# A change to a kernel

A Trainium2 kernel in Tile. Each change is traced through the code before it is run; then its result is given, and at the end why.

## The inputs

From the reference program:

~~~python
D_MODEL = 1024
BATCH = 1
SEQ = 512
DEPTH = 2
GLA_HEADS = 4
GLA_DK = 64
GLA_DV = 128
GLA_RANK = 16
GLA_TAU = 16.0
GLA_CHUNK = 64
DIFF_HEADS = 4
DIFF_DH = 64
DIFF_DV = 2 * DIFF_DH
Q_BLOCK = 128
REL_BUCKETS = 32
REL_MAX_DIST = 128
N_GROUPS = 4
EXPERTS_PER_GROUP = 8
N_EXPERTS = N_GROUPS * EXPERTS_PER_GROUP
TOP_K = 2
D_EXPERT = D_MODEL // 2
RMS_EPS = 1e-6
GLA_QK_W = GLA_HEADS * GLA_DK
GLA_V_W = GLA_HEADS * GLA_DV
DIFF_QK_W = DIFF_HEADS * 2 * DIFF_DH
DIFF_V_W = DIFF_HEADS * DIFF_DV
IN_SPLITS = (GLA_QK_W, GLA_QK_W, GLA_V_W, GLA_V_W, GLA_RANK, GLA_RANK,
             DIFF_QK_W, DIFF_QK_W, DIFF_V_W, D_MODEL, D_MODEL)
D_IN = GLA_QK_W * 2 + GLA_V_W * 2 + GLA_RANK * 2 + DIFF_QK_W * 2 + DIFF_V_W + D_MODEL * 2
kernel_name = 'hybrid_gla_diffattn_hmoe_encoder'
_drawn_inputs = setup_inputs
def setup_inputs(seed: int = 0) -> dict:
    key = jax.random.key(seed)
    ks = jax.random.split(key, 26)
    nrm = lambda k, shape, s: jax.random.normal(k, shape, jnp.float32) * s
    gain = lambda k, shape: 1.0 + 0.05 * jax.random.normal(k, shape, jnp.float32)
    D = D_MODEL
    return {
        'x': nrm(ks[0], (BATCH, SEQ, D), 1.0),
        'c': nrm(ks[1], (BATCH, D), 1.0),
        'w_ada': nrm(ks[2], (DEPTH, D, 6 * D), 0.5 * D ** -0.5),
        'b_ada': nrm(ks[3], (DEPTH, 6 * D), 0.01),
        'norm1_g': gain(ks[4], (DEPTH, D)),
        'norm2_g': gain(ks[5], (DEPTH, D)),
        'w_in': nrm(ks[6], (DEPTH, D, D_IN), D ** -0.5),
        'gla_w_up': nrm(ks[7], (DEPTH, 2, GLA_RANK, GLA_QK_W), GLA_RANK ** -0.5),
        'gla_b_up': nrm(ks[8], (DEPTH, 2, GLA_QK_W), 0.1),
        'gla_norm_g': gain(ks[9], (DEPTH, GLA_DV)),
        'diff_qnorm_g': gain(ks[10], (DEPTH, DIFF_DH)),
        'diff_knorm_g': gain(ks[11], (DEPTH, DIFF_DH)),
        'diff_lambda': nrm(ks[12], (DEPTH, 4, DIFF_DH), 0.1),
        'diff_subnorm_g': gain(ks[13], (DEPTH, DIFF_DV)),
        'rel_bias': nrm(ks[14], (REL_BUCKETS, DIFF_HEADS), 0.5),
        'w_branch_a': nrm(ks[15], (DEPTH, GLA_V_W, D), GLA_V_W ** -0.5),
        'w_branch_b': nrm(ks[16], (DEPTH, DIFF_V_W, D), DIFF_V_W ** -0.5),
        'w_out': nrm(ks[17], (DEPTH, D, D), D ** -0.5),
        'w_router_group': nrm(ks[18], (DEPTH, D, N_GROUPS), D ** -0.5),
        'b_router_group': nrm(ks[19], (DEPTH, N_GROUPS), 0.01),
        'w_router_expert': nrm(ks[20], (DEPTH, D, N_EXPERTS), D ** -0.5),
        'b_router_expert': nrm(ks[21], (DEPTH, N_EXPERTS), 0.01),
        'w_expert_in': nrm(ks[22], (DEPTH, N_EXPERTS, D, 2 * D_EXPERT), D ** -0.5),
        'w_expert_out': nrm(ks[23], (DEPTH, N_EXPERTS, D_EXPERT, D), D_EXPERT ** -0.5),
    }
def setup_inputs(seed=0):
    import zlib
    import numpy as np
    out = dict(_drawn_inputs(seed))
    spreads = {}
    factors = {'b_ada': 3.212,
     'gla_b_up': 5.709,
     'gla_norm_g': 4.387,
     'diff_qnorm_g': 8.0,
     'diff_knorm_g': 8.0,
     'diff_lambda': 5.984,
     'diff_subnorm_g': 4.096,
     'rel_bias': 2.711,
     'b_router_group': 8.0,
     'b_router_expert': 6.913}
    for name, (base, spread) in spreads.items():
        noise = np.random.default_rng([zlib.crc32(name.encode()), seed]).standard_normal(out[name].shape)
        drawn = base * np.exp(spread * noise) if base else spread * noise
        out[name] = __import__('jax').numpy.asarray(drawn.astype(out[name].dtype))
    for name, factor in factors.items():
        out[name] = (out[name] * factor).astype(out[name].dtype)
    return out
~~~

## The kernel

This version passes the check below. Parts that the changes do not touch are left out, as marked.

~~~python
import math
from contextlib import ExitStack
import concourse.bass as bass
import concourse.tile as tile
from concourse import mybir
from concourse.bass import ds
F32 = mybir.dt.float32
F32R = mybir.dt.float32r
BF16 = mybir.dt.bfloat16
I32 = mybir.dt.int32
U8 = mybir.dt.uint8
AF = mybir.ActivationFunctionType
ALU = mybir.AluOpType
AX = mybir.AxisListType
PSUM = bass.MemoryType.PSUM
DRAM = bass.MemoryType.DRAM
P = 128
D = 1024
S = 512
NT = S // P
KT = D // P
H = 4
NE = 32
CAP = 64
NSP = 16
NFIX = 4
NWIDE = 2
NPL = NE + NWIDE
# ... lines 29 to 34 left out
def build(tc, x_in, c_in, w_ada, b_ada, norm1_g, norm2_g, w_in, gla_w_up, gla_b_up, gla_norm_g,
          diff_qnorm_g, diff_knorm_g, diff_lambda, diff_subnorm_g, rel_bias,
          w_branch_a, w_branch_b, w_out, w_rg, b_rg, w_re, b_re, w1, w2, out, depth=2, dbg=None):
    nc = tc.nc
    top = ExitStack()
    def pool(name, side=None, space=None, bufs=1):
# ... lines 41 to 43 left out
        if space is not None:
# ... lines 45 to 48 left out
    wp = top.enter_context(pool("wp"))
    ps_m = top.enter_context(pool("ps_m", space=PSUM))
    ps_s = top.enter_context(pool("ps_s", space=PSUM))
    dr = top.enter_context(pool("dr", space=DRAM))
# ... lines 53 to 55 left out
    def s_bank(name):
        return ps_s.tile([P, 512], F32, tag="s", name=name, bufs=4)
    def const(shape, dt, name):
        return cp.tile(shape, dt, name=name, tag=name)
    ident = const([P, P], F32, "ident")
    nc.gpsimd.memset(ident, 0.0)
    nc.gpsimd.affine_select(ident, ident, pattern=[[-1, P]], compare_op=ALU.not_equal, fill=1.0,
# ... lines 63 to 74 left out
    for k, (step, chan, op) in enumerate([(1, -1, ALU.is_ge), (-1, 1, ALU.is_ge),
                                          (-1, 1, ALU.is_gt), (1, -1, ALU.is_gt)]):
        nc.gpsimd.affine_select(tri[:, k, :], tri[:, k, :], pattern=[[step, P]], compare_op=op, fill=0.0,
# ... lines 78 to 89 left out
    before = const([P, P], BF16, "before")
# ... lines 91 to 93 left out
    nc.gpsimd.affine_select(before, before, pattern=[[1, P]], compare_op=ALU.is_gt, fill=0.0,
                            base=0, channel_multiplier=-1)
    ip_cm = pool("ip")
    ip = ip_cm.__enter__()
    def iota(shape, name, pattern, base=0, chan=0):
        ti = ip.tile([P, 512], I32, tag="iota_i", name=f"{name}_i", bufs=2)
# ... lines 100 to 109 left out
    exp_no = slot_no[:, 0:NE]
    slot_1 = slot_no[:, 1:65]
    caps = iota([8], "caps", [[CAP, 8]], base=CAP)
    unit_no = slot_no[:, 0:NSP]
    pair_no = iota([8], "pair_no", [[2, 8]])
    tie = iota([NE], "tie", [[-1, NE]], base=NE - 1)
    nc.vector.tensor_scalar(tie[:, 0:NFIX], tie[:, 0:NFIX], float(1 << 20), None, op0=ALU.add)
    place = const([P, NPL], F32, "place")
    nc.vector.tensor_copy(place[:, 0:NFIX], exp_no[:, 0:NFIX])
    pv_ = place[:, NFIX:NFIX + 4 * NWIDE].rearrange("p (g c) -> p g c", c=4)
    for c_ in range(2):
# ... lines 121 to 126 stand in the diff
        rb = bp.tile([P, H * 32], F32, tag="acc", name="rb", bufs=2)
        nc.sync.dma_start(rb, rel_bias.rearrange("(o b) h -> o (b h)", o=1).broadcast_to([P, H * 32]))
        rb = rb.rearrange("p (b h) -> p h b", h=H)
        halves = []
        for half in range(2):
            F = wp.tile([P, H, 512], F32, tag="w", name=f"F{half}", bufs=NW)
            o = 512 * half - 511
            for (lo, b), (hi, _) in zip(BUCKETS[:-1], BUCKETS[1:]):
                lo, hi = max(lo, o), min(hi, o + 512)
                if lo < hi:
                    nc.scalar.activation(F[:, :, lo - o:hi - o], rb[:, :, b:b + 1].broadcast_to([P, H, hi - lo]), AF.Copy)
            if half == 1:
                nc.gpsimd.memset(F[:, :, 511:512], 0.0)
            halves.append(F)
        return halves
    def bias_store(halves):
        for half, F in enumerate(halves):
# ... lines 144 to 151 left out
    for l_ in range(2):
        nc.sync.dma_start(rows[24 + 32 * l_:56 + 32 * l_, :], b_ada[l_:l_ + 1, 0:4 * D].rearrange("o (k p) -> (o k) p", p=P))
# ... lines 154 to 157 left out
    p_ = s_bank("vecs_p")
    nc.tensor.transpose(p_[:, 0:88], rows[0:88, :], ident[0:88, 0:88])
    nc.vector.tensor_copy(vecs, p_[:, 0:88])
# ... lines 161 to 163 left out
    ct = pp.tile([P, KT], F32, name="ct")
# ... lines 165 to 168 left out
    gb = pp.tile([P, KT], F32, name="gb")
# ... lines 170 to 175 left out
    def ada_cols(l, j, tp, name):
        t = pp.tile([P, KT], F32, tag=name, name=name, bufs=1)
        v = tp.tile([P, D], F32, tag="bias", name=f"{name}_r", bufs=2)[0:KT, 0:P]
        nc.sync.dma_start(v, rows_d[j].rearrange("o (k p) -> (o k) p", p=P))
        p = s_bank(f"{name}_p")
        nc.tensor.transpose(p[:, 0:KT], v, ident[0:KT, 0:KT])
        nc.vector.tensor_tensor(t, p[:, 0:KT], bcol[:, l, 8 * j:8 * j + 8], op=ALU.add)
        return t
    rows_d = dr.tile([6, 1, D], F32, name="rows_d")
    def ada_ahead(l, j, ap, slot):
        acc = ap.tile([P, D], F32, tag="acc", name=f"acc{l}_{j}", bufs=2)
        for q in range(4):
            w = slot(f"wada{l}_{j}{q}").rearrange("p a n -> p (a n)").rearrange("p (k n) -> p k n", k=2)
# ... lines 189 to 195 left out
        def total():
            p = s_bank(f"acc{l}_{j}_p")
            for n in range(2):
                ns = slice(n * 512, (n + 1) * 512)
                nc.tensor.matmul(p[64 * n:64 * n + 1, :], ones[:, 0:1], acc[:, ns], start=True, stop=True)
            for n in range(2):
                ns, r_ = slice(n * 512, (n + 1) * 512), slice(64 * n, 64 * n + 1)
                nc.scalar.activation(acc[r_, ns], p[r_, :], AF.Copy)
# ... lines 204 to 212 left out
    def rstd_of(ss, n, tp):
# ... lines 214 to 218 left out
        yi = tp.tile([P, w_], I32, tag="rs_y", name="rs_y", bufs=1)
# ... lines 220 to 223 left out
        nc.vector.tensor_scalar(yi, ss.bitcast(I32), 1, None, op0=ALU.logical_shift_right)
# ... lines 225 to 239 left out
    def low_part(lo, src, hi, spare=None):
        flip[0] += 1
        if flip[0] % 4 == 0 if spare is None else spare:
# ... lines 243 to 249 left out
    def project(src, act, name, sp, natural, evac, ready=(), spare=0):
        nk = src.shape[0] // P
        banks = [mm_bank(f"{name}_b{j}") for j in range(4)]
        for q in range(nk // 4):
            w = ready[q] if q < len(ready) else load_w(src[q * 512:(q + 1) * 512].rearrange("(k p) n -> p k n", p=P), f"{name}_w{q}")
            for kk in range(4):
# ... lines 256 to 258 left out
                nc.scalar.activation(whi, w[:, kk, :], AF.Copy)
                low_part(wlo, w[:, kk, :], whi, k < spare if spare else None)
                ahi, alo = act(k)
                for j in range(4):
                    js = slice(j * P, (j + 1) * P)
# ... lines 264 to 269 left out
    xs = dr.tile([NT, P, D], F32, name="xs")
    x_src = x_in.rearrange("o (t p) d -> (o t) p d", p=P)
    shift = {0: pp.tile([P, KT], F32, name="shift0")}
    gain = {0: pp.tile([P, KT], F32, name="gain0")}
    first_ada, first_w = [], []
    ss0 = ap0.tile([P, NT], F32, name="ss0")
    def load_quarter(q):
        w = ap0.tile([P, KT, 2, 256], F32, tag="w0", name=f"wada0_q{q}", bufs=4)
        for a in range(2):
            for i, j in enumerate((1, 0)):
# ... lines 280 to 282 left out
        first_ada.append(w)
# ... lines 284 to 286 left out
    for q in range(4):
        load_quarter(q)
        if q % 2 == 0:
            w = wp.tile([P, 4, 512], F32, tag="w", name=f"qk0_w{q}", bufs=NW)
            first_w.append(w)
# ... lines 292 to 295 left out
    def add_quarter(q):
        acc = ap0.tile([P, 2, 256], F32, tag="acc", name=f"acc0_q{q}", bufs=2)
        for k in range(KT):
# ... lines 299 to 314 left out
    for l in range(depth):
        lam_init = 0.8 - 0.6 * math.exp(-0.3 * l)
        slot_h = lambda dt, nm: pp.tile([P, 512], dt, tag="h", name=nm, bufs=2 * KT)
# ... lines 318 to 329 left out
        with pool(f"n1_{l}") as n1:
            def across(k):
                p = s_bank(f"xT{l}_{k}")
                for t in range(NT):
                    src = xn[t // 2][:, t % 2, :] if l == 0 else x[:, t, :]
                    ins = nc.tensor.transpose(p[:, t * P:(t + 1) * P], src[:, k * P:(k + 1) * P], ident)
# ... lines 336 to 355 left out
                    xg_[k] = n1.tile([P, S], F32, tag="xg", name=f"xg{l}_{k}", bufs=KT)
# ... lines 357 to 367 left out
            def first_qk():
# ... lines 369 to 390 left out
                V, G = nc.vector, nc.gpsimd
# ... lines 392 to 530 left out
            th = g.tile([P, 512], F32, tag="on", name=f"th{l}_{j}", bufs=2)
# ... lines 532 to 542 left out
        def out_norm(po, gain, name, wpool, oT, h, nb):
            sq = wpool.tile([P, NT, P], F32, tag="on", name=f"{name}_sq", bufs=nb)
# ... lines 545 to 549 left out
            on = wpool.tile([P, NT, P], F32, tag="on", name=f"{name}_on", bufs=nb)
# ... lines 551 to 553 left out
            pt = s_bank(f"{name}_T")
# ... lines 555 to 558 left out
        def gla_decays(h):
            n_ = f"g{l}_{h}"
# ... lines 561 to 595 left out
        def gla_chunks(h, qdT, kiT, dec):
            n_ = f"g{l}_{h}"
# ... lines 598 to 626 left out
        def gla_out(h, qdT, aT, st, so):
            n_ = f"g{l}_{h}"
# ... lines 629 to 640 left out
        now = gla_decays(0)
# ... lines 642 to 652 left out
        for h in range(H):
            next_vector()
            got = gla_chunks(h, *now)
            next_vector()
            if h + 1 < H:
                now = gla_decays(h + 1)
# ... lines 659 to 679 left out
        nc.vector.tensor_reduce(le, lp, axis=AX.X, op=ALU.add)
# ... lines 681 to 700 left out
        for h in range(H):
            n_ = f"a{l}_{h}"
# ... lines 703 to 707 left out
            for c_ in range(2):
                cs = slice(h * P + 64 * c_, h * P + 64 * c_ + 64)
                for src, nm in ((dq, "q"), (dk, "k")):
                    pt = s_bank(f"{n_}_t{nm}{c_}")
                    nd = a.tile([P, NT, 2, 64], F32, tag="on", name=f"{n_}_{nm}n{c_}", bufs=5)
                    nc.vector.tensor_tensor(
                        nd, src[:, :, cs].rearrange("p t (o d) -> p t o d", o=1).broadcast_to([P, NT, 2, 64]),
                        ss8[:, 0 if nm == "q" else 1, :, 2 * h + c_].rearrange(
                            "p (t o d) -> p t o d", o=1, d=1).broadcast_to([P, NT, 2, 64]), op=ALU.mult)
                    for t in range(NT):
                        nc.tensor.transpose(pt[:, t * P:(t + 1) * P], nd[:, t].rearrange("p o d -> p (o d)"), ident)
                    hi_ = a.tile([P, S], F32R, tag=nm + "h", name=f"{n_}_{nm}h{c_}", bufs=2)
                    if nm == "q":
                        lo_ = a.tile([P, S], F32R, tag="ql", name=f"{n_}_ql{c_}", bufs=2)
                        nc.scalar.activation(hi_, pt, AF.Copy, scale=gqk)
                        nc.vector.scalar_tensor_tensor(lo_, pt, gqk, hi_.bitcast(F32), op0=ALU.mult, op1=ALU.subtract)
                        qh.append(hi_)
                        ql.append(lo_)
                    else:
                        nc.scalar.activation(hi_, pt, AF.Copy)
                        nc.vector.tensor_tensor(hi_[64:128], pt[64:128], hi_[64:128].bitcast(F32), op=ALU.subtract)
                        kk_.append(hi_)
            po = s_bank(f"{n_}_o")
            for qt in range(NT):
                m_ = f"{n_}_{qt}"
                mx = a.tile([P, 2], F32, tag="mx", name=f"{m_}_mx", bufs=3)
                sm = a.tile([P, 2], F32, tag="sm", name=f"{m_}_sm", bufs=3)
                es = []
                for c_ in range(2):
                    pl = s_bank(f"{m_}_l{c_}")
                    qs = slice(qt * P, (qt + 1) * P)
                    nc.tensor.matmul(pl, qh[c_][:, qs], kk_[c_], start=True, stop=False)
                    nc.tensor.matmul(pl, ql[c_][:, qs], kk_[c_], start=False, stop=True)
                    e = a.tile([P, S], F32, tag="e", name=f"{m_}_e{c_}", bufs=4)
# ... lines 742 to 746 left out
                    es.append(e)
# ... lines 748 to 751 left out
                pw = s_bank(f"{m_}_w")
                for k in range(NT):
                    nc.tensor.transpose(pw[:, k * P:(k + 1) * P], es[0][:, k * P:(k + 1) * P], ident)
                wT = a.tile([P, S], F32, tag="on", name=f"{m_}_wT", bufs=5)
                nc.scalar.activation(wT, pw, AF.Copy)
# ... lines 757 to 759 left out
            for i in range(2):
                obT[i][h] = slot_o(F32R, f"obT{l}_{i}{h}")
            out_norm(po, sbg.rearrange("p (o d) -> p o d", o=1).broadcast_to([P, NT, P]), f"{n_}_n", a, obT, h, 5)
        def gate(c0, dst, slot, name):
            for n in range(2):
# ... lines 765 to 767 left out
                project(w_in[l, :, c0 + 512 * n:c0 + 512 * (n + 1)], hact, f"{name}{l}_{n}", d1, False, evac)
        ta, tb, mh, ml = [None] * KT, [None] * KT, [None] * KT, [None] * KT
        gate(3104, ta, slot_b, "ga")
        for n in range(2):
# ... lines 772 to 774 left out
            project(w_branch_a[l, :, 512 * n:512 * (n + 1)], lambda k: (oaT[0][k], oaT[1][k]),
                    f"ya{l}_{n}", d1, False, evac)
# ... lines 777 to 793 left out
        for n in range(2):
            def evac(j, bank, n=n):
# ... lines 796 to 798 left out
                mh[k] = slot_a(F32R, f"mh{l}_{k}")
                ml[k] = (slot_a if k == 0 else slot_b)(F32R, f"ml{l}_{k}")
                nc.scalar.activation(mh[k], ta[k], AF.Copy)
                low_part(ml[k], ta[k], mh[k])
            project(w_branch_b[l, :, 512 * n:512 * (n + 1)], lambda k: (obT[0][k], obT[1][k]),
                    f"yb{l}_{n}", d1, False, evac)
        wr = rw.tile([P, KT, 36], F32, name="wr")
# ... lines 806 to 813 left out
        shT = e_.tile([P, KT, 36], F32, tag="tm", name=f"shT{l}", bufs=2)
        p = s_bank(f"brs{l}_p")
        nc.vector.tensor_tensor(shT, wr, sh2c.rearrange("p (k o) -> p k o", o=1).broadcast_to([P, KT, 36]), op=ALU.mult)
        nc.vector.tensor_reduce(brs, shT.rearrange("p k n -> p n k"), axis=AX.X, op=ALU.add)
# ... lines 818 to 831 left out
        R = ea.tile([P, NT, NE], F32, name="R")
        G = ea.tile([P, NT, NE], F32, name="G")
        turn_D = [0]
        def slot_D(dt, shape, name):
            turn_D[0] += 1
            return (ea if turn_D[0] % 2 else mp).tile(shape, dt, tag="Dt", name=name, bufs=1)
        def evac_x(n):
            def evac(j, bank):
                ns = slice(512 * n, 512 * (n + 1))
                tm = e_.tile([P, 512], F32, tag="tm", name=f"tm{l}_{n}{j}", bufs=2)
# ... lines 842 to 844 left out
        project(w_out[l, :, 0:512], lambda k: (mh[k], ml[k]), f"wo{l}_0", d1, True, evac_x(0))
        lgt = rw.tile([P, NT, 36], F32, name=f"lgt{l}", tag="lgt")
        ss = rw.tile([P, NT], F32, name=f"ss2_{l}", tag="ss2")
        hT, xG, hh, hl = ({} for _ in range(4))
        for what, t, n in ((hT, 0, 0), (hT, 1, 0), (hT, 2, 0), (hT, 3, 0), (xG, 0, 0), (xG, 0, 1), (hT, 0, 1), (hT, 1, 1),
                           (xG, 1, 0), (xG, 1, 1), (hT, 2, 1), (hT, 3, 1), (xG, 2, 0), (xG, 2, 1), (xG, 3, 0), (xG, 3, 1)):
            what[t, n] = slot_h(F32, f"{'hT' if what is hT else 'xG'}{l}_{t}{n}n")
        lg0 = rw.tile([P, NT, 36], F32, name=f"lg0_{l}", tag="lg0")
        ssh = rw.tile([P, 2, NT], F32, name=f"ssh_{l}", tag="ssh")
        def scaled(t, n):
            ns = slice(512 * n, 512 * (n + 1))
            nc.scalar.activation(hT[t, n], x[:, t, ns], AF.Square, accum_out=ssh[:, n, t:t + 1])
            nc.vector.tensor_tensor(xG[t, n], x[:, t, ns], G2[:, ns], op=ALU.mult)
        def turned(t, n):
            pt = s_bank(f"hT{l}_{t}{n}p")
            for k in range(4):
                ins = nc.tensor.transpose(pt[:, k * P:(k + 1) * P], xG[t, n][:, k * P:(k + 1) * P], ident)
                if n:
                    tc.keep_in_program_order(ins)
            nc.scalar.activation(hT[t, n], pt, AF.Copy)
        def route(pr, t, n):
            for k in range(4):
                ins = nc.tensor.matmul(pr, hT[t, n][:, k * P:(k + 1) * P], wr[:, 4 * n + k, :], start=(k == 0), stop=(k == 3))
                if n:
                    tc.keep_in_program_order(ins)
# ... lines 870 to 872 left out
        def logits(t):
            pr = s_bank(f"router{l}_{t}")[:, 0:36]
            route(pr, t, 1)
            nc.vector.tensor_tensor(lgt[:, t, :], pr, lg0[:, t, :], op=ALU.add)
            nc.vector.scalar_tensor_tensor(lgt[:, t, :], lgt[:, t, :], ss[:, t:t + 1], brs, op0=ALU.mult, op1=ALU.add)
        def normed(t):
            for n in range(2):
                ns = slice(512 * n, 512 * (n + 1))
                if t < 2:
                    hn = xG[t, n]
                    nc.vector.scalar_tensor_tensor(hn, xG[t, n], ss[:, t:t + 1], sh2[:, ns], op0=ALU.mult, op1=ALU.add)
                else:
# ... lines 885 to 890 stand in the diff
                nc.gpsimd.tensor_tensor(hl[t, n], hn, hh[t, n].bitcast(F32), op=ALU.subtract)
        tt = nc.vector.tensor_tensor
        rmax = lambda o, i: nc.vector.tensor_reduce(o, i, axis=AX.X, op=ALU.max)
        rsum = lambda o, i: nc.vector.tensor_reduce(o, i, axis=AX.X, op=ALU.add)
        bc3 = lambda ap, n: ap.rearrange("p (t o) -> p t o", o=1).broadcast_to([P, ap.shape[1], n])
        row3 = lambda ap, nt, n: ap.rearrange("p (o n) -> p o n", o=1).broadcast_to([P, nt, n])
        in_groups = lambda ap: ap.rearrange("p t (g e) -> p t g e", g=4)
        def both(a, b):
# ... lines 899 to 901 left out
        def assign(a, b, make, before_it):
            nt = b - a
            vt = lambda nm, n, dt=F32: make(nt * n, nm, dt).rearrange("p (t n) -> p t n", t=nt)
            def first_max(dst, val, top, n, tmp, nm):
                tt(tmp, val, bc3(top, n), op=ALU.is_equal)
                tt(tmp, tmp, row3(down8[:, 8 - n:8], nt, n), op=ALU.mult)
                mx_ = make(nt, nm)
# ... lines 909 to 915 left out
            es_, ev = in_groups(vt(f"es_{a}", 32)), vt(f"ev{a}", 8)
            tt(es_, in_groups(lgt[:, a:b, 4:36]), both(ohg, ev)[0], op=ALU.mult)
            rsum(ev, es_.rearrange("p t g e -> p t e g"))
# ... lines 919 to 927 left out
            Mh = vt(f"Mh{a}", NE, BF16)
# ... lines 929 to 931 left out
        def counts(d):
            a, Mhs = d["a"], d["Mh"]
            d["bank"] = bank = s_bank(f"rank{l}_{a}")
            for t in range(a, a + 2):
                o_ = bank[:, (t - a) * NE:(t - a + 1) * NE]
# ... lines 937 to 939 left out
        def ranks(d, R_):
            nc.vector.scalar_tensor_tensor(R_, d["bank"][:, 0:2 * NE].rearrange("p (t e) -> p t e", t=2), 1.0, d["all"],
                                           op0=ALU.add, op1=ALU.mult)
        def gates(d, G_):
            a, make, ohg, t8 = d["a"], d["make"], d["ohg"], d["t8"]
            ge = d["t4"]
            tt(ge, d["gl"], bc3(d["gm"], 4), op=ALU.subtract)
            nc.scalar.activation(ge, ge, AF.Exp)
            pg = make(2, f"pg{a}")
            rsum(pg, ge)
            nc.vector.reciprocal(pg, pg)
            ex = d["mk"]
            tt(ex, d["ev"], bc3(d["m1"], 8), op=ALU.subtract)
            nc.scalar.activation(ex, ex, AF.Exp)
            se, p2 = make(2, f"se{a}"), make(2, f"p2{a}")
            rsum(se, ex)
            nc.vector.reciprocal(se, se)
            tt(p2, d["m2"], d["m1"], op=ALU.subtract)
            nc.scalar.activation(p2, p2, AF.Exp)
            tt(p2, p2, se, op=ALU.mult)
            den = make(2, f"den{a}")
            tt(den, se, p2, op=ALU.add)
            nc.vector.reciprocal(den, den)
            tt(den, den, pg, op=ALU.mult)
            tt(se, se, den, op=ALU.mult)
            tt(p2, p2, den, op=ALU.mult)
            gk = d["e2"]
            tt(gk, d["oh1"], bc3(se, 8), op=ALU.mult)
            tt(t8, d["oh2"], bc3(p2, 8), op=ALU.mult)
            tt(gk, gk, t8, op=ALU.add)
            tt(in_groups(G_), *both(ohg, gk), op=ALU.mult)
        def one_hot(D_, R_, n):
            return nc.vector.tensor_tensor(
                D_.rearrange("p (e s) -> p e s", e=n),
                R_.rearrange("p (e o) -> p e o", o=1).broadcast_to([P, n, CAP]),
                slot_1.rearrange("p (o s) -> p o s", o=1).broadcast_to([P, n, CAP]), op=ALU.is_equal)
        def gather_into(bank, k, D_, W, ts):
            for t in ts:
                for kk in range(2):
                    n_, k_ = divmod(k + kk, 4)
                    cs = slice(k_ * P, (k_ + 1) * P)
                    o_ = bank[:, kk * W:(kk + 1) * W]
                    ins = nc.tensor.matmul(o_, hh[t, n_][:, cs], D_[t], start=(t == 0 and kk == 0), stop=False)
                    if t < 2:
                        tc.keep_in_program_order(ins)
                    nc.tensor.matmul(o_, hl[t, n_][:, cs], D_[t], start=False, stop=(t == NT - 1 and kk == 1))
# ... lines 986 to 989 left out
        for q in (1, 0):
            w = load_w(w_out[l, q * 512:(q + 1) * 512, 512:1024].rearrange("(k p) n -> p k n", p=P), f"wo{l}_1w{q}")
            for kk in range(4):
# ... lines 993 to 999 left out
                nc.scalar.activation(whi, w[:, kk, :], AF.Copy)
# ... lines 1001 to 1003 left out
        def products(j, lo, hi):
            js = slice(j * P, (j + 1) * P)
            for i in range(lo, hi):
                k = (i + 4) % KT
                three(banks[j], (mh[k][:, js], ml[k][:, js]), wo[k], i == 0, i == KT - 1)
            if hi == KT:
# ... lines 1010 to 1012 left out
        if dbg == "mix":
            for j in range(NT):
                products(j, 0, KT)
        else:
            pr0 = s_bank(f"router{l}_h")
            early = lambda t: route(pr0[:, t * 36:(t + 1) * 36], t, 0)
# ... lines 1019 to 1022 left out
            early(0)
            early(1)
# ... lines 1025 to 1027 left out
            early(2)
            early(3)
# ... lines 1030 to 1043 left out
            early = assign(0, 2, lambda n, nm, dt=F32: ea.tile([P, n], dt, name=nm), [])
            D0 = slot_D(F32R, [P, NT, 256], f"D{l}_0")
            gbank = {}
            def begin(k):
                gbank[k] = mm_bank(f"m{l}_0_g{k}")
                gather_into(gbank[k], k, [D0[:, 0, :], D0[:, 1, :]], 256, (0, 1))
# ... lines 1050 to 1054 left out
            counts(early)
            products(3, 7, 8)
            ranks(early, R[:, 0:2])
            for t in range(2):
                hot = one_hot(D0[:, t, :], R[:, t, 0:4], 4)
# ... lines 1060 to 1079 left out
        m_cm = pool(f"m_{l}")
        m = m_cm.__enter__()
        tok_no = m.tile([P, S], F32, name="tok_no")
        oh_p = m.tile([P, NPL, NE], F32, name="oh_p")
        eid = m.tile([P, NPL], I32, name="eid")
        oh_u = m.tile([P, NSP, NE], F32, name="oh_u")
        base = m.tile([P, NSP], F32, name="base")
        uid = m.tile([P, NSP], I32, name="uid")
        npair = m.tile([P, 1], I32, name="npair")
# ... lines 1089 to 1091 left out
        mp = mp_cm.__enter__()
        tok_i = mp.tile([P, S], I32, tag="Sm", name=f"tok_i{l}", bufs=2)
        nc.gpsimd.iota(tok_i, pattern=[[1, S]], base=1, channel_multiplier=0)
        nc.gpsimd.tensor_copy(tok_no, tok_i)
        late = assign(2, 4, lambda n, nm, dt=F32: r.tile([P, n], dt, name=nm), early["Mh"])
        counts(late)
        pk_ = late["bank"]
        for t in range(NT):
            nc.tensor.matmul(pk_[:, 2 * NE:3 * NE], ones_h, late["Mh"][t], start=(t == 0), stop=(t == NT - 1))
        normed(2)
        normed(3)
        ranks(late, R[:, 2:4])
        def select(oh, n, name):
            picked = []
            for src, nm in ((R, "R"), (G, "G")):
                t2 = mp.tile([P, 4, NT, NE], F32, tag="t2", name=f"{name}_t2{nm}", bufs=1)[:, 0:n]
                nc.vector.tensor_tensor(t2, src.rearrange("p (o t) e -> p o t e", o=1).broadcast_to([P, n, NT, NE]),
                                        oh.rearrange("p n (o e) -> p n o e", o=1).broadcast_to([P, n, NT, NE]), op=ALU.mult)
                d = mp.tile([P, 4, NT], F32, tag="c" + nm, name=f"{name}_c{nm}", bufs=2)[:, 0:n]
                nc.vector.tensor_reduce(d, t2, axis=AX.X, op=ALU.add)
                picked.append(d.rearrange("p n t -> p t n"))
            return picked
        def order():
            cnt, key, rk = (r.tile([P, NE], F32, name=nm) for nm in ("cnt", "key", "rk"))
            nc.vector.tensor_copy(cnt, pk_[:, 2 * NE:3 * NE])
            nc.vector.scalar_tensor_tensor(key, cnt, float(NE), tie, op0=ALU.mult, op1=ALU.add)
            sq_ = slot_D(F32, [P, NE, NE], f"sq_{l}")
            across = lambda ap, n: ap.rearrange("p (o e) -> p o e", o=1).broadcast_to([P, n, NE])
            along = lambda ap, n: ap.rearrange("p (e o) -> p e o", o=1).broadcast_to([P, n, NE])
            tt(sq_, across(key, NE), along(key, NE), op=ALU.is_gt)
            rsum(rk, sq_)
            tt(oh_p, across(rk, NPL), along(place, NPL), op=ALU.is_equal)
            ef = r.tile([P, NPL], F32, name="ef")
            for p0, n in ((NPL - NE, NE), (0, NPL - NE)):
                tt(sq_[:, 0:n], oh_p[:, p0:p0 + n], across(exp_no, n), op=ALU.mult)
                rsum(ef[:, p0:p0 + n], sq_[:, 0:n])
            nc.vector.tensor_copy(eid, ef)
            ext, un = r.tile([P, NE], F32, name="ext"), r.tile([P, NE], F32, name="un")
            nc.vector.tensor_scalar(ext, rk, float(NFIX), float(CAP), op0=ALU.is_ge, op1=ALU.mult)
            nc.vector.tensor_scalar(un, rk, float(NFIX + NWIDE), None, op0=ALU.is_lt)
            tt(ext, ext, un, op=ALU.mult)
            tt(cnt, cnt, ext, op=ALU.subtract)
            u3 = mp.tile([P, NE, 8], F32, tag="Sm", name=f"u3_{l}", bufs=2)
            tt(u3, cnt.rearrange("p (e o) -> p e o", o=1).broadcast_to([P, NE, 8]),
               caps.rearrange("p (o k) -> p o k", o=1).broadcast_to([P, NE, 8]), op=ALU.is_gt)
            rsum(un, u3)
            ca, cb = r.tile([P, NE], F32, name="ca"), r.tile([P, NE], F32, name="cb")
            nc.vector.tensor_copy(ca, un)
            sft = 1
            while sft < NE:
                nc.vector.tensor_copy(cb[:, 0:sft], ca[:, 0:sft])
                tt(cb[:, sft:NE], ca[:, sft:NE], ca[:, 0:NE - sft], op=ALU.add)
                ca, cb = cb, ca
                sft *= 2
            ue = lambda ap: ap.rearrange("p (o e) -> p o e", o=1).broadcast_to([P, NSP, NE])
            uj = lambda ap: ap.rearrange("p (j o) -> p j o", o=1).broadcast_to([P, NSP, NE])
# ... lines 1148 to 1153 left out
            nc.vector.tensor_scalar(base, base, 1.0, float(CAP), op0=ALU.add, op1=ALU.mult)
            tt(oh_u, ue(exp_no), uj(uf), op=ALU.is_equal)
            uq = mp.tile([P, NSP, NE], F32, tag="Sm", name=f"uq_{l}", bufs=2)
# ... lines 1157 to 1160 left out
            nc.vector.tensor_scalar(uf, uf, float(NE - 1), None, op0=ALU.min)
            nc.vector.tensor_copy(uid, uf)
            u8 = r.tile([P, 8], F32, name="u8")
            nc.vector.tensor_scalar(u8, pair_no, ca[:, NE - 1:NE], None, op0=ALU.is_lt)
            nf = r.tile([P, 1], F32, name="nf")
            rsum(nf, u8)
            nc.vector.tensor_copy(npair, nf)
        def holds(Gc, n, name):
            tgs = mp.tile([P, NT, 10], F32R, tag="tgs", name=f"{name}_tgs", bufs=2)
            nc.vector.tensor_copy(tgs[:, :, 0], tok_id)
            nc.vector.tensor_copy(tgs[:, :, 1], tok_id)
# ... lines 1172 to 1194 stand in the diff
        def place_for(name):
            n = turn[0]
            turn[0] += 1
            pl, tag, nb = first_tags[n] if n < len(first_tags) else tags[(n - len(first_tags)) % len(tags)]
            return pl.tile([P, 2, D], F32, tag=tag, name=name, bufs=nb)
        def part(wd, e, rs, cs, t_):
            v = t_.rearrange("p a d -> p (a d)").rearrange("p (k n) -> p k n", n=cs.stop - cs.start)
            if isinstance(e, int):
# ... lines 1203 to 1207 left out
        def ahead(wd, e, name):
            held = {}
            def rows(k, n):
                q = k // 2
                if q not in held:
                    held[q] = part(wd, e, slice(q * 256, (q + 1) * 256), slice(0, D), place_for(f"{name}{q}"))
                return held[q][:, k % 2, 512 * n:512 * (n + 1)]
            return rows
        def by_columns(wd, e, name):
            held = {}
            def rows(k, n):
                if n not in held:
                    held[n] = part(wd, e, slice(0, 512), slice(512 * n, 512 * (n + 1)), place_for(f"{name}{n}"))
                return held[n][:, k, :]
            return rows
        def one_by_one(wd, e, buf):
            def rows(k, n):
                if n == 0:
                    nc.sync.dma_start(buf, wd[l][ds(e, 1), k * P:(k + 1) * P, :].rearrange("e p n -> p (e n)"))
# ... lines 1227 to 1240 stand in the diff
                        steps.pop(0)()
                    self.pgu = [mm_bank(f"{name}_gu{n_}") for n_ in range(2)]
                pgu = self.pgu
                for k in range(lo, hi):
                    if steps and k and k % 2 == 0:
                        steps.pop(0)()
                    ws = [[w(k, n_) for w in self.w1s] for n_ in range(2)]
                    for n_ in range(2):
                        for i, h_ in enumerate(self.hs):
                            nc.tensor.matmul(pgu[n_][h_, :], xg[:, k, d0 + h_.start:d0 + h_.stop],
# ... lines 1251 to 1265 stand in the diff
                nc.scalar.activation(self.h, pgu[0], AF.Silu)
                nc.vector.scalar_tensor_tensor(self.h, self.h, gt, pgu[1], op0=ALU.mult, op1=ALU.mult)
            def turn(self):
                ph = s_bank(f"{self.name}_hT")
                for k in range(4):
                    nc.tensor.transpose(ph[:, k * P:(k + 1) * P], self.h[:, k * P:(k + 1) * P], ident)
                self.hT = mp.tile([P, 512], F32, tag="hTe", name=f"{self.name}_hTe", bufs=2)
                nc.scalar.activation(self.hT, ph, AF.Copy)
            def result(self):
# ... lines 1275 to 1277 left out
                if self.split:
# ... lines 1279 to 1281 left out
                for n, k, i in order_:
                    h_ = self.hs[i]
                    nc.tensor.matmul(py[n][h_, :], self.hT[:, k * P + h_.start:k * P + h_.stop],
                                     self.w2s[i](k, n), start=(k == 0), stop=(k == 3))
                for n in range(2):
                    self.parted(py, n)
            def parted(self, py, n):
                ym = sh2
                if n == 0:
                    y = mp.tile([P, 2, D], F32R, tag="y", name=f"{self.name}_y", bufs=2)
                    self.yh, self.yl = y[:, 0, :], y[:, 1, :]
                ns = slice(512 * n, 512 * (n + 1))
                nc.vector.tensor_tensor(ym[:, ns], py[n], g2b[:, ns], op=ALU.mult)
                nc.scalar.activation(self.yh[:, ns], ym[:, ns], AF.Copy)
                if self.split:
                    nc.vector.tensor_tensor(self.yl[:, ns], ym[:, ns], self.yh[:, ns].bitcast(F32), op=ALU.subtract)
                else:
                    low_part(self.yl[:, ns], ym[:, ns], self.yh[:, ns])
            def add(self, t, n):
                ns = slice(512 * n, 512 * (n + 1))
                pc_ = s_bank(f"{self.name}_c{t}{n}")
                nc.tensor.matmul(pc_, self.Sm[:, t * P:(t + 1) * P], self.yh[:, ns], start=True, stop=False)
                nc.tensor.matmul(pc_, self.Sm[:, t * P:(t + 1) * P], self.yl[:, ns], start=False, stop=True)
                nc.vector.tensor_tensor(x[:, t, ns], x[:, t, ns], pc_, op=ALU.add)
            def combine(self, ts):
# ... lines 1307 to 1330 stand in the diff
            return [weights(p_, s_, [0] if big and s_ == 0 else [2 * s_, 2 * s_ + 1]) for s_ in range(n // 2)]
        def weights(p_, s_, cs):
            es_ = [p_ + c if p_ < NFIX else nc.sync.value_load(eid[0:1, p_ + c:p_ + c + 1], min_val=0, max_val=NE - 1) for c in cs]
# ... lines 1334 to 1340 stand in the diff
                with tc.For_i(0, n_more, 1) as it:
                    nm = f"m{l}_d"
                    es_ = [nc.sync.value_load(uid[0:1, ds(it * 2 + i, 1)], min_val=0, max_val=NE - 1) for i in range(2)]
                    Rc, Gc = select(oh_u[:, ds(it * 2, 2), :], 2, nm)
# ... lines 1345 to 1365 stand in the diff
                        for w in u.w2s:
                            w(k, 0)
                    us[1].hidden(0, 2)
                elif u.split:
                    u.hidden(0, 4)
                    last.combine(range(NT))
                    u.hidden(4)
# ... lines 1373 to 1392 stand in the diff
            ns = slice(512 * n, 512 * (n + 1))
            for t in range(NT):
                last.add(t, n)
                dst = xs[t] if l + 1 < depth else out[0, t * P:(t + 1) * P, :]
                nc.sync.dma_start(dst[:, ns], x[:, t, ns])
        mp_cm.__exit__(None, None, None)
        r_cm.__exit__(None, None, None)
        m_cm.__exit__(None, None, None)
# ... lines 1401 to 1415 left out
def kernel(**inputs):
# ... lines 1417 to 1421 left out
    for name in _INS:
        a = _np.ascontiguousarray(inputs[name])
        arrays[f"in_{name}_dram"] = a
        args.append(nc.dram_tensor(f"in_{name}_dram", a.shape, mybir.dt.from_np(a.dtype), kind="ExternalInput").ap())
    for i, (shape, dtype) in enumerate(_OUTS):
        args.append(nc.dram_tensor(f"out_{i}_dram", shape, mybir.dt.from_np(_np.dtype(dtype)),
# ... lines 1428 to 1432 left out
~~~

## The check

Each version is built for the chip and then run in the instruction-level simulator with its race detector on. The run must end, and the outputs must be finite and agree with the reference within bounds. A version can fail by a data race, a semaphore race, a deadlock, NaN or inf, wrong values, a read of memory that it has not written, or a refusal by the build. The simulator fills memory that was never written with NaN and refuses most reads of bytes that still belong to an earlier tile. Tile gives a tile its slot at its first write; tiles of one tag take their slots in the order in which the code first writes them, while other ready work may be reordered; a deadlock over slots is found when the kernel is built. The race detector takes semaphore waits and drains, with what follows from them, as order. Queue order serves between TensorE's matmuls and transposes, except in the row-tile case below; on another engine it does not order a compute instruction's write after an earlier compute instruction's read, whatever the distance. It also counts as data races, when nothing orders them, two engines on one PSUM bank and 32-partition quadrant, reads included; two matmuls from different row tiles of one tiling mode into one bank and quadrant; and two Pool instructions in which different Q7 cores both read or both write the same 16 partitions, the cores being counted from each operand's start partition. A wait on an engine's compute instruction covers its earlier compute instructions. Most reads of SBUF or PSUM bytes last written under another tensor's name are refused, padding included.

## Change 1, to the kernel above

~~~diff
--- before.py
+++ after.py
@@ -121,6 +121,12 @@
         nc.vector.tensor_copy(pv_[:, :, c_], exp_no[:, NFIX:NFIX + NWIDE])
     nc.vector.tensor_copy(pv_[:, :, 2:4], exp_no[:, NFIX + NWIDE:NFIX + 3 * NWIDE].rearrange("p (g c) -> p g c", c=2))
     nc.vector.tensor_copy(place[:, NFIX + 4 * NWIDE:NPL], exp_no[:, NFIX + 3 * NWIDE:NE])
+    hrow = [[dr.tile([S + 1, 512], F32, name=f"hrow{l_}_{n}") for n in range(2)] for l_ in range(2)]
+    zt = ip.tile([P, 512], I32, tag="iota_i", name="zeros", bufs=2).bitcast(F32)
+    nc.gpsimd.memset(zt, 0.0)
+    for l_ in range(2):
+        for n in range(2):
+            nc.gpsimd.dma_start(hrow[l_][n][0:1, :], zt[0:1, :])
     ip_cm.__exit__(None, None, None)
     skew = dr.tile([H, P, SPAN], F32, name="skew")
     def bias_table(bp):
@@ -885,6 +891,7 @@
                     hn = mp.tile([P, 512], F32, tag="sg", name=f"hn{l}", bufs=2) if t == NT - 1 and n else xG[t, n]
                     nc.scalar.activation(hn, xG[t, n], AF.Copy, scale=ss[:, t:t + 1])
                     nc.gpsimd.tensor_tensor(hn, hn, sh2[:, ns], op=ALU.add)
+                nc.gpsimd.dma_start(hrow[l][n][1 + t * P:1 + (t + 1) * P, :], hn)
                 hh[t, n] = slot_h(F32R, f"hh{l}_{t}{n}")
                 hl[t, n] = slot_h(F32R, f"hl{l}_{t}{n}")
                 nc.scalar.activation(hh[t, n], hn, AF.Copy)
@@ -1172,23 +1179,50 @@
             nc.vector.tensor_copy(tgs[:, :, 2:2 + n], Gc)
             nc.vector.tensor_tensor(tgs[:, :, 2 + n:2 + 2 * n], Gc, tgs[:, :, 2:2 + n].bitcast(F32), op=ALU.subtract)
             return tgs
-        def gather(Rc, n, name, steps=None):
+        def hots(Rc, n, name, ts, Dt=None):
+            Dt = Dt if Dt is not None else slot_D(F32R, [P, NT, 256], f"{name}_D")
+            for t in ts:
+                ins = one_hot(Dt[:, t, 0:n * CAP], Rc[:, t, :], n)
+            return Dt, ins
+        def gather(n, name):
             W = n * CAP
-            begun = 2 if steps is not None else 0
-            Dt = D0 if begun else slot_D(F32R, [P, NT, 256], f"{name}_D")
-            for t in range(begun, NT):
-                ins = one_hot(Dt[:, t, 0:W], Rc[:, t, :], n)
             xg = mp.tile([P, KT, 256], F32, tag="xg", name=f"{name}_x", bufs=2)
             def step(k):
-                pg_ = gbank[k] if begun else s_bank(f"{name}_g{k}")
-                gather_into(pg_, k, [Dt[:, t, 0:W] for t in range(NT)], W, range(begun, NT))
+                pg_ = gbank[k]
+                gather_into(pg_, k, [D0[:, t, 0:W] for t in range(NT)], W, range(2, NT))
                 nc.scalar.activation(xg[:, k:k + 2, 0:W], pg_[:, 0:2 * W].rearrange("p (k s) -> p k s", k=2), AF.Copy)
-            if steps is None:
-                for k in range(0, KT, 2):
-                    step(k)
-            else:
-                steps += [lambda k=k: step(k) for k in range(0, KT, 2)]
-            return Dt, xg, ins
+            return xg, [lambda k=k: step(k) for k in range(0, KT, 2)]
+        def marks(Dt, tgs, n, s_, name):
+            d0 = P * s_
+            pi = s_bank(f"{name}_i")
+            for t in range(NT):
+                nc.tensor.matmul(pi[:, 0:2 + 2 * n], Dt[:, t, d0:d0 + P], tgs[:, t, 0:2 + 2 * n], start=(t == 0), stop=(t == NT - 1))
+            tok = mp.tile([P, 1], F32, tag="tok", name=f"{name}_tok", bufs=4)
+            gt = mp.tile([P, 1], F32, tag="gt", name=f"{name}_gt", bufs=4)
+            nc.vector.tensor_copy(tok, pi[:, 0:1])
+            for i in range(2):
+                g0, h_ = 2 + 2 * s_ + i, slice(64 * i, 64 * i + 64)
+                nc.vector.tensor_reduce(gt[h_], pi[h_, g0:g0 + n + 1:n], axis=AX.X, op=ALU.add)
+            return tok, gt
+        def fetch(tok, name):
+            idx = mp.tile([P, 1], I32, tag="idx", name=f"{name}_idx", bufs=2)
+            nc.vector.tensor_copy(idx, tok)
+            rows_ = []
+            for n_ in range(2):
+                rows_.append(slot_h(F32, f"{name}_r{n_}"))
+                nc.gpsimd.indirect_dma_start(out=rows_[n_], out_offset=None, in_=hrow[l][n_],
+                                             in_offset=bass.IndirectOffsetOnAxis(ap=idx, axis=0))
+            return rows_
+        def bring(got, name):
+            xg = mp.tile([P, KT, 256], F32, tag="xg", name=f"{name}_x", bufs=2)
+            for s_, (_, _, rows_) in enumerate(got):
+                for n_ in range(2):
+                    pt = s_bank(f"{name}_xT{s_}{n_}")
+                    for k in range(4):
+                        nc.tensor.transpose(pt[:, k * P:(k + 1) * P], rows_[n_][:, k * P:(k + 1) * P], ident)
+                    nc.scalar.activation(xg[:, 4 * n_:4 * n_ + 4, s_ * P:(s_ + 1) * P],
+                                         pt.rearrange("p (k s) -> p k s", k=4), AF.Copy)
+            return xg
         turn = [0]
         tags = [(wa, "wa", NWA)] * NWA + [(wb, "wb", NWB)] * NWB + [(wp, "w", NW)] * NW
         first_tags = tags[:NWA] + tags[-NW:] + tags[NWA:NWA + NWB] + [(mp, "xg", 2), (mp, "y", 2), (mp, "y", 2)]
@@ -1227,14 +1261,13 @@
                 return buf[:, 512 * n:512 * (n + 1)]
             return rows
         class Slots:
-            def __init__(self, w1s, w2s, got, s_, name, split=False):
+            def __init__(self, w1s, w2s, s_, name, split=False):
                 self.split = split
-                self.w1s, self.w2s, self.got, self.s_, self.name = w1s, w2s, got, s_, name
+                self.w1s, self.w2s, self.s_, self.name = w1s, w2s, s_, name
                 ne = len(w1s)
                 self.hs = [slice(i * P // ne, (i + 1) * P // ne) for i in range(ne)]
             def hidden(self, lo=0, hi=KT):
-                Dt, xg, tgs, n = self.got
-                d0, name = P * self.s_, self.name
+                xg, d0, name = self.xg, P * self.s_, self.name
                 if lo == 0:
                     if steps:
                         steps.pop(0)()
@@ -1251,15 +1284,9 @@
                                              ws[n_][i], start=(k == 0), stop=(k == KT - 1))
                 if hi < KT:
                     return
-                pi = s_bank(f"{name}_i")
-                for t in range(NT):
-                    nc.tensor.matmul(pi[:, 0:2 + 2 * n], Dt[:, t, d0:d0 + P], tgs[:, t, 0:2 + 2 * n], start=(t == 0), stop=(t == NT - 1))
-                tok = mp.tile([P, 1], F32, tag="tok", name=f"{name}_tok", bufs=2)
-                gt = mp.tile([P, 1], F32, tag="gt", name=f"{name}_gt", bufs=2)
-                nc.vector.tensor_copy(tok, pi[:, 0:1])
-                for i in range(2):
-                    g0, h_ = 2 + 2 * self.s_ + i, slice(64 * i, 64 * i + 64)
-                    nc.vector.tensor_reduce(gt[h_], pi[h_, g0:g0 + n + 1:n], axis=AX.X, op=ALU.add)
+                if self.marks is None:
+                    self.marks = marks(D0, tgs0, 4, self.s_, name)
+                tok, gt = self.marks
                 self.Sm = mp.tile([P, S], F32R, tag="Sm", name=f"{name}_S", bufs=2)
                 nc.vector.tensor_scalar(self.Sm, tok_no, tok, None, op0=ALU.is_equal)
                 self.h = mp.tile([P, 512], F32, tag="sg", name=f"{name}_sg", bufs=2)
@@ -1307,24 +1334,16 @@
                 for t in ts:
                     for n in range(2):
                         self.add(t, n)
-        def group(p_):
+        def start(p_):
             nm = f"m{l}_{p_}"
             n = min(4, NPL - p_)
-            if p_ < NFIX:
-                Rc, Gc = R[:, :, 0:4], G[:, :, 0:4]
-            else:
-                Rc, Gc = select(oh_p[:, p_:p_ + n, :], n, nm)
-            big = NFIX <= p_ < NFIX + 4 * NWIDE
-            if big:
+            Rc, Gc = select(oh_p[:, p_:p_ + n, :], n, nm)
+            if NFIX <= p_ < NFIX + 4 * NWIDE:
                 nc.vector.tensor_scalar(Rc[:, :, 1], Rc[:, :, 1], float(CAP), None, op0=ALU.subtract)
-            *got, ins = gather(Rc, n, nm, steps if p_ < NFIX else None)
-            if p_ < NFIX:
-                with tc.issue_after(ins.ins):
-                    gates(early, G[:, 0:2])
-                    gates(late, G[:, 2:4])
-                    order()
-            got = (*got, holds(Gc, n, nm), n)
-            return got
+            return hots(Rc, n, nm, range(NT))[0], holds(Gc, n, nm), n, nm
+        def find(Dt, tgs, n, nm):
+            got = [marks(Dt, tgs, n, s_, f"{nm}{s_}") for s_ in range(n // 2)]
+            return [(*m_, fetch(m_[0], f"{nm}{s_}")) for s_, m_ in enumerate(got)]
         def passes(p_):
             n = min(4, NPL - p_)
             big = NFIX <= p_ < NFIX + 4 * NWIDE
@@ -1334,7 +1353,7 @@
             nm = f"m{l}_{p_}{s_}"
             return Slots([ahead(w1, e, f"{nm}_w1{i}") for i, e in enumerate(es_)],
                          [(by_columns if p_ + 2 >= NPL else ahead)(w2, e, f"{nm}_w2{i}") for i, e in enumerate(es_)],
-                         None, s_, nm, p_ + 2 >= NPL)
+                         s_, nm, p_ + 2 >= NPL)
         def rest():
             n_more = nc.values_load(npair[0:1, 0:1], min_val=0, max_val=8)
             with tc.If(n_more > 0):
@@ -1345,21 +1364,34 @@
                     for i in range(2):
                         nc.vector.tensor_scalar(Rc[:, :, i], Rc[:, :, i], base[:, ds(it * 2 + i, 1)], None, op0=ALU.subtract)
                     bufs = (G2, mp.tile([P, 2, D], F32, tag="y", name=f"{nm}_w", bufs=2)[:, 0, :])
+                    got = find(hots(Rc, 2, nm, range(NT))[0], holds(Gc, 2, nm), 2, nm)
                     u = Slots([one_by_one(w1, e, b) for e, b in zip(es_, bufs)],
-                              [one_by_one(w2, e, b) for e, b in zip(es_, bufs)], (*gather(Rc, 2, nm)[:2], holds(Gc, 2, nm), 2), 0, nm)
+                              [one_by_one(w2, e, b) for e, b in zip(es_, bufs)], 0, nm)
+                    u.xg, u.marks = bring(got, nm), got[0][:2]
                     u.hidden()
                     u.turn()
                     u.result()
                     u.combine(range(NT))
         steps = []
         groups = [0, 12, 4, 16, 20, 8, 24, 28, 32]
-        todo, us = group(groups[0]), passes(groups[0])
+        _, ins = hots(R[:, :, 0:4], 4, f"m{l}_0", range(2, NT), D0)
+        with tc.issue_after(ins.ins):
+            gates(early, G[:, 0:2])
+            gates(late, G[:, 2:4])
+            order()
+        tgs0 = holds(G[:, :, 0:4], 4, f"m{l}_0")
+        xg, steps = gather(4, f"m{l}_0")
+        us = passes(groups[0])
+        for u in us:
+            u.xg, u.marks = xg, None
         last = None
         for gi in range(len(groups)):
-            for u in us:
-                u.got = todo
             now = us
             for s_, u in enumerate(now):
+                more_ = s_ == len(now) - 1 and gi + 1 < len(groups)
+                if more_:
+                    nxt = start(groups[gi + 1])
+                mid = lambda: find(*nxt) if more_ else None
                 if gi == 0 and s_ == 0:
                     u.hidden()
                     for k in (0, 2):
@@ -1373,20 +1405,24 @@
                     u.turn()
                     last = None
                 else:
-                    u.hidden(2 if gi == 0 else 0)
+                    u.hidden(2 if gi == 0 else 0, 5)
+                    got = mid()
+                    u.hidden(5)
                 if last:
                     last.combine((0, 1))
                 if not u.split:
                     u.turn()
                 if last:
                     last.combine((2, 3))
-                if s_ == len(now) - 1 and gi + 1 < len(groups):
+                if more_:
                     us = passes(groups[gi + 1])
                     if gi == 5:
                         for w, k in [(w, k) for k in (0, 2) for w in u.w2s] + [(w, k) for k in (0, 2) for w in us[0].w1s]:
                             w(k, 0)
                         rest()
-                    todo = group(groups[gi + 1])
+                    xg = bring(got, f"m{l}_{groups[gi + 1]}")
+                    for s2, v in enumerate(us):
+                        v.xg, v.marks = xg, got[s2][:2]
                 u.result()
                 last = u
         for n in range(2):
~~~

### Trace

**Step 1. The hunks in order.**
- 121: four DRAM tiles `hrow[l_][n]` of `[513, 512]`. A zero tile `zt` (tag `iota_i`, bufs 2) is stored to row 0 of each by Pool DMA.
- 885: `normed` stores each `hn` to rows `1 + t*P` and up of `hrow[l][n]`.
- 1172: `gather` splits into `hots` (tag `Dt`, through `slot_D`), `gather` (first group only), `marks` (tags `s`, `tok`, `gt`), `fetch` (`idx`, tag `h`, indirect DMA) and `bring` (`xg`, `s`).
- 1227/1251: `Slots` loses `got` and reads `self.xg` and `self.marks`; `marks(D0, tgs0, ...)` is called late when `marks` is None. `tok` and `gt` go from 2 to 4 bufs.
- 1307/1334: `group` becomes `start` and `find`; `passes` drops an argument.
- 1345: `rest` uses `find` and `bring`.
- 1360 to 1405: the driver builds group 0 by hand, calls `start` of the next group before the last pass's `hidden`, and `find` between `hidden(.., 5)` and `hidden(5)`.

**Step 2. The zero row.** `nc.gpsimd.memset(zt, 0.0)` writes the whole tile under the name `zeros`, and the DMA reads `zt[0:1, :]`, 512 F32. The bitcast keeps 4 bytes. The DMA writes row 0 only. The pool `ip` exits just after in the code, but Tile makes a release depend on every accessor, so the DMA read is covered.

**Step 3. The token rows.** For t = 0 rows 1..128 are written, for t = 1 rows 129..256, and for t = 3 rows 385..512 of 513. The index is `tok`, compared elsewhere with `tok_no`, whose iota has `base=1`: 1..512 for a filled slot and 0 for an empty one, which reaches the zero row. Both limits lie inside `S + 1` rows. Source and destination are F32, so no cast is involved, and Pool is where the Trainium skill's DMA page puts indirect DMAs. The read after write through DRAM runs on Tile's tracked tiles `hrow`, with a semaphore, as that page demands. `hn` on tag `sg` for t = 3, n = 1 is still live under the DMA; its release waits for it.

**Step 4. `bring`.** For s_ = 0 and n_ = 0, four 128x128 transposes fill one 512-column F32 bank, exactly 2 KiB. ScalarE copies it to `xg[:, 0:4, 0:128]`; n_ = 1 gives `xg[:, 4:8, ...]`. `hidden` reads `xg[:, k, d0 + ...]` with `d0 = P * s_`. With n = 2 only s_ = 0 is written and only d0 = 0 is read. The layout agrees.

**Step 5. `h` slots.** Does `fetch` find slots in tag `h` (bufs 16)? They are held by `hh` and `hl`, 16 tiles. Their last readers are the four `step` calls. `steps` has 4 entries; `us[0].hidden()` pops two at `lo == 0` and one each at k = 2 and 4, so all are written in the code before the first `find`. The slots come free.

**Step 6. `Dt` slots, counted by hand.** `return (ea if turn_D[0] % 2 else mp).tile(shape, dt, tag="Dt", name=name, bufs=1)`, with `turn_D = [0]` set anew in each layer.
- Turn 1: `D0 = slot_D(F32R, [P, NT, 256], f"D{l}_0")`, in `ea`.
- Turn 2: `sq_` in `order()`, in `mp`.
- `hots(R[:, :, 0:4], ..., D0)` passes `Dt`, so it takes no turn.
- Turn 3: `start(12)` calls `hots(Rc, n, nm, range(NT))` without `Dt`, so it goes to `ea`, the one slot that `D0` occupies.

No further call stands in the printed lines. When is `D0` last read? The old code read it in each pass's `hidden`, and `group(groups[1])` came after the `hidden` of the last pass. The new order has to be run.

**Step 7. The driver at gi = 0.** `passes(0)` has n = 4, and 0 is below NFIX so `big` is false: two passes, s_ = 0 and 1, both with `u.marks = None`.
- s_ = 0: `more_` is false. `u.hidden()` runs to KT and calls `marks(D0, tgs0, 4, 0, name)`. Then `us[1].hidden(0, 2)` returns at `hi < KT`, without marks.
- s_ = 1: `more_` is true, so `nxt = start(12)`: `select`, then `hots`, whose first `one_hot` is the first write of the turn-3 tile. Next come `u.hidden(2, 5)`, which returns early, then `got = mid()`, which is `find`, whose `marks` multiplies the new `Dt` into `pi = s_bank(...)`. Only then `u.hidden(5)`, where `self.marks is None` still holds and `marks(D0, tgs0, 4, 1, name)` is called.

So `D0` has a reader written after the first write of its successor in a one-buffer tag. That alone need not be fatal: `one_hot` waits for the slot and the TensorE work on `D0` may be taken ahead of it. The question is whether anything holds that later `marks(D0)` behind the new tile.

**Step 8. Following the wait.** `marks` takes `pi` from `ps_s`, tag `s`, bufs 4, and tiles of one tag get their first writes in code order.
- Turn-3 `Dt` needs `D0` released, hence `marks(D0, ..., s_ = 1)` done.
- That call's first write to its `pi` comes behind the two `pi` tiles of `find` in tag `s`, which are earlier in the code.
- The `pi` of `find` is first written by `nc.tensor.matmul(pi[...], Dt[:, t, d0:d0 + P], ...)`, which reads the turn-3 `Dt`.
- The turn-3 `Dt` is written by `one_hot`, which waits for the slot.

The chain closes on itself. Tags `tok` and `gt` close a second ring: `find` writes its two `tok` tiles before the one for s_ = 1, and no buffer count changes code order. Four banks in `s` do not help either, since the order of first writes binds, not a shortage.

**Step 9. Could a different turn rescue it?** Lines 1148 to 1153 and 1157 to 1160 inside `order()` are left out, and a further `slot_D` call there would move `start(12)` to `mp`. The printed `uq` and `u3` take tag `Sm` instead, so the count of three stands on the printed lines.

**Step 10. Remaining places.** `tgs` has 2 bufs: `tgs0` and that of group 12 live together, which fits. At later groups `u.marks` is already set from `got`, so each `Dt` is finished with in `find` before the next `start`; the ring is peculiar to the first group. `got` is set in the `else` branch only, and the split pass (group 32, n = 2) is last with `more_` false, so no stale `got` is used. In `rest`, `find` finishes with its `Dt` at once. `gates` and `order` precede `holds(G...)` in the code, so `G` is written first.

**Step 11. Weighing.** The index range, zero row and layout hold. The certain fault, met on every schedule, is the cyclic slot wait between `D0` in `ea` tag `Dt` and the `pi` banks in tag `s` at gi = 0, s_ = 1. It should be met while the kernel is being scheduled, before any value is computed. The forecast is a deadlock found by the build; the residual doubt is a hidden `slot_D` call.

Verdict before the run: it deadlocks (chance of passing: 8 in 100).

### Result

The version deadlocked.

~~~text
DeadlockException: Deadlock detected!
Tile m0_4_tgs_5197 (needed by I-5198, InstTensorCopy from kernel.py::1177) is waiting for a slot of tag 'tgs' of pool 'mp_0' (bufs=2); all of that tag's slots are held by m0_0_tgs_4653, m0_12_tgs_4827.
Tile m0_12_D_4822 (needed by I-4823, InstTensorTensor from kernel.py::979) is waiting for a slot of tag 'Dt' of pool 'ea_0' (bufs=1); all of that tag's slots are held by D0_0_4329.
Tile m0_20_t2G_5889 (needed by I-5890, InstTensorTensor from kernel.py::1115) is waiting for a slot of tag 't2' of pool 'mp_0' (bufs=1); all of that tag's slots are held by m0_20_t2R_5885.
Tile m0_20_cR_5887 (needed by I-5888, InstTensorReduce from kernel.py::1118) is waiting for a slot of tag 'cR' of pool 'mp_0' (bufs=2); all of that tag's slots are held by m0_12_cR_4816, m0_16_cR_5514.
Tile m0_120_w112_5084 (needed by I-5085, InstDMACopy from kernel.py::1240) is waiting for a slot of tag 'w' of pool 'wp' (bufs=4); all of that tag's slots are held by m0_01_w200_5025, m0_120_w101_5070, m0_120_w102_5082, m0_120_w111_5072.
If the tiles on a line above must be live at the same time, raise bufs= for their tag or give some of them another tag.
  line 1465, in kernel: with tile.TileContext(nc) as tc:
~~~

## Trying a fix

Step 8 found this ring. The message's `m0_12_D_4822` is its turn-3 tile, waiting for the one `Dt` slot of `ea_0`, held by `D0_0_4329`. Pass 1's `marks(D0, tgs0, ...)` has to precede `start(12)` in the code, which also frees `m0_0_tgs_4653`.

~~~diff
--- before.py
+++ after.py
@@ -1391,4 +1391,6 @@
                 more_ = s_ == len(now) - 1 and gi + 1 < len(groups)
                 if more_:
+                    if u.marks is None:
+                        u.marks = marks(D0, tgs0, 4, s_, u.name)
                     nxt = start(groups[gi + 1])
                 mid = lambda: find(*nxt) if more_ else None
~~~

Every reader of `D0` and `tgs0` now stands before group 12's first `one_hot`, so the `Dt`, `s`, `tok` and `gt` orders agree. Four `tok` and `gt` buffers hold the two current and two next tiles. Later groups already carry marks. The remaining risk is a fault the deadlock hid: the indirect reads of `hrow` inside the loop of `rest`, or a race through DRAM. The index range and layout favour a pass. Chance of passing: 72 in 100.

The patched version passed the check.

The run confirms that the deadlock is gone and that nothing behind it fails the check; the patched version was not run on a chip. The patch cures the fault for the check, keeps every part of the change, and gives up only the late place of pass 1's `marks`. "has to precede `start(12)`" is too strong: a slot other than `D0`'s for the turn-3 tile would also open the ring, and so would a place for that `marks` between `start(12)` and `find`.

## Why change 1 failed

The rule that decides the case comes from the check: tiles of one tag are first written in code order, and a tile of a one-buffer tag waits until the last use of the tile before it. Here the two rules pull opposite ways, because the last reader of `D0` itself writes a tile, `pi`, that stands in tag `s` behind the `pi` tiles of `find`, which need the successor of `D0`. No line of the message names `s`; that link rests on the printed code and the order of first writes.

The kernel before the change took the same turns up to group 12, but called `group(groups[gi + 1])` after the last pass's `hidden`.

On a chip. The build stops while the instructions are being ordered, so no program exists and nothing reaches a chip.

The trace in hindsight. The forecast was right, and by the real cause. Steps 6 and 7 and the first ring of step 8 decided it. The patched version leaves the turns as they are and changes only where pass 1's `marks` stands, and it passes, so the late reader was an essential link of the ring.

Step 1 is false in "`passes` drops an argument": `passes(p_)` is unchanged; the argument dropped is the `None` in the `Slots(...)` call inside `weights`.

Step 8 is false in "Tags `tok` and `gt` close a second ring": the matmuls of `marks` that read `D0` write only `pi`. The `tok` copy and the `gt` reductions come after them and read only `pi`, so their wait does not hold `D0`.

Step 5 is too broad in "Their last readers are the four `step` calls": `step` reads only t = 2 and 3 (`range(2, NT)`), while the `hh` and `hl` tiles of t = 0 and 1 are read through `begin`. Both come before the first `find`, so the conclusion stands.

Step 9 rested on left-out lines of `order()`; the message settles it by naming the pool of group 12's tile. The run of the patched version showed no second fault.

To carry over. When a change starts the next group's tiles before the current group's last reader, count which slot the new tile draws and whether it must wait for a tile that this reader still uses. Then check whether a tile that the reader must write stands, in a shared tag, behind a tile that needs the new one.
